# A change to a kernel

A Trainium2 kernel in Tile. Each change is traced through the code before it is run; then its result is given, and at the end why.

## The inputs

From the reference program:

~~~python
D_MODEL = 1024
BATCH = 1
SEQ = 2048
DEPTH = 2
GRID_W = 64
CTX_LEN = 256
D_CHUNK = D_MODEL // 4
D_ATTN = D_MODEL // 2
D_LRU = D_MODEL // 4
D_MIX = D_CHUNK + D_ATTN + D_LRU
CHUNK = 128
A_GROUPS = 4
A_GDIM = D_CHUNK // A_GROUPS
HEAD_DIM = 64
N_HEADS = D_ATTN // HEAD_DIM
N_KV_HEADS = N_HEADS // 4
GQA_GROUP = N_HEADS // N_KV_HEADS
D_KV = N_KV_HEADS * HEAD_DIM
Q_BLOCK = 128
ROPE_THETA = 10000.0
LRU_BLOCKS = 4
LRU_BDIM = D_LRU // LRU_BLOCKS
CONV_W = 4
LRU_C = 8.0
N_DIR = 2
IN_SPLITS = (D_CHUNK, D_CHUNK, D_CHUNK,
             D_ATTN, D_KV, D_KV, D_ATTN,
             D_LRU, D_LRU)
IN_OFFSETS = tuple(int(s) for s in np.cumsum(IN_SPLITS)[:-1])
D_IN = int(sum(IN_SPLITS))
ALPHA = (2.0 * DEPTH) ** 0.25
BETA = (8.0 * DEPTH) ** -0.25
LN_EPS = 1e-6
RMS_EPS = 1e-6
kernel_name = "hybrid_parallel_groups_dit_block"
_first_inputs = setup_inputs
_narrow_inputs = setup_inputs
~~~

The reference program's inputs, by name, type and shape:

~~~text
x: float32 [1, 2048, 1024]
c: float32 [1, 1024]
ctx: float32 [1, 256, 1024]
c_ctx: float32 [1024]
w_ada: float32 [2, 1024, 3072]
b_ada: float32 [2, 3072]
w_in: float32 [2, 1024, 2560]
a_norm_g: float32 [2, 256]
a_norm_b: float32 [2, 256]
a_ws: float32 [2, 4, 128, 128]
a_bs: float32 [2, 4, 128]
q_norm_g: float32 [2, 64]
k_norm_g: float32 [2, 64]
conv_w: float32 [2, 4, 256]
conv_b: float32 [2, 256]
lru_wr: float32 [2, 2, 4, 64, 64]
lru_br: float32 [2, 2, 256]
lru_wi: float32 [2, 2, 4, 64, 64]
lru_bi: float32 [2, 2, 256]
lru_lam: float32 [2, 2, 256]
w_o: float32 [2, 1024, 1024]
ln_g: float32 [2, 1024]
ln_b: float32 [2, 1024]
~~~

## The kernel

This version passes the check below. Parts that the changes do not touch are left out, as marked.

~~~python
import math
from contextlib import ExitStack
import concourse.bass as bass
import concourse.tile as tile
from concourse import mybir
from concourse._compat import with_exitstack
F32 = mybir.dt.float32
F16 = mybir.dt.float16
BF16 = mybir.dt.bfloat16
I32 = mybir.dt.int32
AF = mybir.ActivationFunctionType
OP = mybir.AluOpType
AX = mybir.AxisListType.X
PSUM = bass.MemoryType.PSUM
DRAM = bass.MemoryType.DRAM
D = 1024
KC = 8
SEQ = 2048
CTX = 256
TB = 256
NB = 1 + SEQ // TB
# ... lines 22 to 27 left out
def rows_bcast(src, n, parts=128):
    return bass.AP(tensor=src.tensor, offset=src.offset, ap=[[0, parts], [1, n]])
@with_exitstack
def tile_hybrid_groups(
    ctx: ExitStack, tc: tile.TileContext,
    x, c, ctxt, c_ctx, w_ada, b_ada, w_in, a_norm_g, a_norm_b, a_ws, a_bs,
    q_norm_g, k_norm_g, conv_w, conv_b, lru_wr, lru_br, lru_wi, lru_bi, lru_lam,
    w_o, ln_g, ln_b, rope, out,
):
    nc = tc.nc
    DEPTH = w_in.shape[0]
    V, S, G, T = nc.vector, nc.scalar, nc.gpsimd, nc.tensor
# ... lines 40 to 53 stand in the diff
    x1_d = dr.tile([SEQ, D], F32, name="x1_d")
    c1_d = dr.tile([CTX, D], F32, name="c1_d")
    KK = cst.tile([128, 2, NKT, 128], F16, name="KK")
# ... lines 57 to 101 stand in the diff
        wh = pool.tile([128, KC, w], F16, name=f"wh_{g}")
        wl = pool.tile([128, KC, w], F16, name=f"wl_{g}")
        Wt[l][g] = (wh, wl)
        for k in range(KC):
            wf = stage()
            nc.sync.dma_start(wf, w_in[l, k * 128:(k + 1) * 128, c0:c0 + w])
            if k % 2:
                S.activation(wh[:, k], wf, AF.Copy, scale=WS)
            else:
                G.tensor_scalar(wh[:, k], wf, WS, 1.0, op0=OP.mult, op1=OP.mult)
            V.scalar_tensor_tensor(wl[:, k], wf, WS, wh[:, k], op0=OP.mult, op1=OP.subtract)
            yield
    Wt = [{} for _ in range(DEPTH)]
    def pump(gens, n):
        while n and gens:
            try:
                next(gens[0])
                n -= 1
            except StopIteration:
                gens.pop(0)
    def layer(l):
        last = l == DEPTH - 1
        x_src = x[0] if l == 0 else x1_d
        c_src = ctxt[0] if l == 0 else c1_d
        x_dst = out[0] if last else x1_d
# ... lines 127 to 132 stand in the diff
        lp = lctx.enter_context(tc.tile_pool(name=f"lp{l}", bufs=1))
        hbl = [None, None]
        hbc = lp.tile([128, 2], F32, name="hbc")
        def z_phase():
            st = ExitStack()
# ... lines 138 to 215 stand in the diff
                cnt[0] += 1
                return zp.tile([128, 512], F32, name="wf", tag=t, bufs=2 if t in ("gt1", "lra", "sag") else 1)
            order = ["cc", "ag", "kv", "uv", "bg"]
            def ada_gate():
                for h in range(2):
                    ps = pp.tile([2, 512], F32, name="gtp", tag="zps", bufs=4)
                    c0 = 2 * D + h * 512
                    for k in range(KC):
                        w = zp.tile([128, 512], F32, name="wga", tag="xm", bufs=2)
                        nc.sync.dma_start(w, w_ada[l, k * 128:(k + 1) * 128, c0:c0 + 512])
                        yield
                        T.matmul(ps, vcs[:, k], w, start=(k == 0), stop=(k == KC - 1))
                    bt = zp.tile([2, 512], F32, name="gbt", tag="sbg")
# ... lines 229 to 238 stand in the diff
                n = TB
                rx = rxb[b]
                xr = zp.tile([128, 2, n], F32, name="xr", tag="xr")
                for cc in range(2):
                    V.tensor_scalar(xr[:, cc], rx[:, cc, 0:n], pc[:, 12 + cc:13 + cc], pc[:, 20 + cc:21 + cc],
# ... lines 244 to 254 left out
                for d in range(2):
                    gt = []
# ... lines 257 to 273 left out
                    th = zp.tile([128, 2, n], F32, name="th", tag="th")
                    S.activation(th, r, AF.Tanh)
                    a = zp.tile([128, 2, n], F32, name="lra", tag="lra", bufs=2)
                    S.activation(a, r, AF.Exp, scale=-1.0)
                    S.activation(r, a, AF.Square)
                    V.scalar_tensor_tensor(th, r, 1.0, th, op0=OP.add, op1=OP.mult)
                    S.activation(th, th, AF.Sqrt)
                    G.tensor_tensor(ig, ig, xr, op=OP.mult)
# ... lines 282 to 288 stand in the diff
                                                 0.0 if b == 0 else hfl[cc], op0=OP.mult, op1=OP.add)
                            hfl[cc] = hc[:, cc:cc + 1]
                        V.tensor_copy(hc, h[:, :, n - 1])
                        if full(b):
# ... lines 293 to 307 left out
            xT = {}
            side = []
            def start(g):
                if next(g, 0) is None:
                    side.append(g)
# ... lines 313 to 315 left out
                        side.remove(g)
            def prep(b):
                ci = 0 if b else 1
# ... lines 319 to 339 stand in the diff
                                     scale=adaT[l][1][:, k, ci:ci + 1])
                    ks = slice(2 * k2, 2 * k2 + 2)
                    G.tensor_scalar(xh[:, ks], xm, 1.0, 1.0, op0=OP.mult, op1=OP.mult)
                    V.tensor_tensor(xl[:, ks], xm, xh[:, ks], op=OP.subtract)
                xT[b] = (xh, xl)
            def nat(xT_b, t, g, c0=0):
                xh, xl = xT_b
# ... lines 347 to 349 left out
                ts = slice(t * 128, (t + 1) * 128)
# ... lines 351 to 355 left out
            def gmlp(b, uv, sag):
# ... lines 357 to 363 left out
                for t in range(2):
                    V.tensor_scalar(uv[:, t, 256:512], uv[:, t, 256:512], mv[:, t, 0:1], rv[:, t:t + 1],
                                    op0=OP.subtract, op1=OP.mult)
# ... lines 367 to 375 stand in the diff
                    yield
                ga = pp.tile([128, 4, 2, 64], F32, name="ga", tag="zps", bufs=4)
                for g in range(4):
                    gs = slice(g * 64, (g + 1) * 64)
                    T.matmul(ga[:, g], wsh[:, g], vh[:, :, gs], start=True, stop=False)
                    T.matmul(ga[:, g], wsh[:, g], vl[:, :, gs], start=False, stop=False)
                    T.matmul(ga[:, g], wsl[:, g], vh[:, :, gs], start=False, stop=True)
                for g in range(4):
                    gs = slice(g * 64, (g + 1) * 64)
                    V.scalar_tensor_tensor(sag[:, :, gs], ga[:, g], bs[:, g:g + 1], sag[:, :, gs],
                                           op0=OP.add, op1=OP.mult)
                yield
                yield
                yt = pp.tile([128, 2, n], F32, name="yt", tag="tr", bufs=2)
# ... lines 390 to 396 stand in the diff
            def heads(b, qk, ss):
                h0 = 0 if full(b) else 8
                nh = 10 - h0
# ... lines 400 to 407 left out
                for t in range(2):
# ... lines 409 to 411 left out
                    t1 = zp.tile([128, 10, 64], F32, name="t1", tag="t1")
# ... lines 413 to 416 left out
                    else:
                        rp = zp.tile([128, 2, 64], F32, name="rp", tag="rp")
                        r0 = (b - 1) * TB + t * 128
# ... lines 420 to 425 left out
                        t2 = zp.tile([128, 10, 64], F32, name="t2", tag="t2")
# ... lines 427 to 448 left out
                for t in range(2):
                    yield
                    kt = 2 * b + t
                    ts = slice(t * 128, (t + 1) * 128)
# ... lines 453 to 464 left out
                if full(b):
                    nc.sync.dma_start(QSd[b], QS)
            def block(b, bi):
                xh, xl = xTb = xT.pop(b)
                if bi + 1 < NB:
# ... lines 470 to 476 stand in the diff
                    cs = slice(cc * 128, (cc + 1) * 128)
                    for k in range(KC):
                        T.matmul(ps, wh[:, k, cs], xh[:, k], start=(k == 0), stop=False)
                        T.matmul(ps, wh[:, k, cs], xl[:, k], start=False, stop=False)
                        T.matmul(ps, wl[:, k, cs], xh[:, k], start=False, stop=(k == KC - 1))
# ... lines 482 to 485 left out
                    if cc == 1:
                        if b <= 1:
                            V.memset(rx[:, :, 0:2], 0.0)
                        else:
                            V.tensor_copy(rx[:, :, 0:2], rxb[b - 1][:, :, n:n + 2])
# ... lines 491 to 497 stand in the diff
                    if cc % 2:
                        tick()
                if full(b):
                    nc.sync.dma_start(LRd[b][1], sg)
                qk = [zp.tile([128, 10, 64], F32, name=f"qk{t}", tag="qk", bufs=2) for t in range(2)]
                ss = zp.tile([128, 2, 10], F32, name="ss", tag="ss")
                if full(b):
                    sag = zp.tile([128, 2, 256], F32, name="sag", tag="sag", bufs=2)
# ... lines 506 to 513 left out
                for t in range(2):
                    kt = 2 * b + t
                    c0 = 0 if full(b) else 256
# ... lines 517 to 528 left out
                if full(b):
# ... lines 530 to 535 left out
                    for t in range(2):
                        sbg = zp.tile([128, 512], F32, name="sbg", tag="sbg")
                        ps = nat(xTb, t, "bg")
                        S.activation(sbg, ps, AF.Silu, scale=IW)
                        nc.sync.dma_start(SBd[b][:, t], sbg)
# ... lines 541 to 547 stand in the diff
                    block(b, bi)
                    while bi + 1 < NB and border[bi + 1] not in xT:
                        tick()
# ... lines 551 to 560 stand in the diff
                        nc.sync.dma_start(lr[:, 0:3], LRd[b][0:3, :, cc].rearrange("a p t -> p a t"))
                        hb = lr[:, 2]
                    else:
                        nc.sync.dma_start(lr, LRd[b][:, :, cc].rearrange("a p t -> p a t"))
                        hb = p.tile([128, TB], F32, name="hb", tag=f"hb{cc}", bufs=2)
                        V.tensor_tensor_scan(hb[:, ::-1], lr[:, 2, ::-1], lr[:, 3, ::-1], hbl[cc],
                                             op0=OP.mult, op1=OP.add)
# ... lines 568 to 582 stand in the diff
            def wo_prep():
                for k in range(KC):
                    wf = p.tile([128, D], F32, name="wof", tag="xw", bufs=2)
                    nc.sync.dma_start(wf, w_o[l, k * 128:(k + 1) * 128])
                    yield
                    S.activation(OH[:, k], wf, AF.Copy, scale=WS)
                    V.scalar_tensor_tensor(OL[:, k], wf, WS, OH[:, k], op0=OP.mult, op1=OP.subtract)
                    yield
# ... lines 591 to 604 left out
            blk, sbs, yas = {}, {}, {}
            def load(b):
                QS = p.tile([128, 8, TB], F16, name="aQS", tag="aQS", bufs=2)
                nc.sync.dma_start(QS, QSd[b])
                QB = p.tile([65, 8, TB], F16, name="aQB", tag="aQB", bufs=2)
# ... lines 610 to 612 left out
                sb = p.tile([128, 2, 512], F32, name="asb", tag="asb", bufs=2)
                nc.sync.dma_start(sb, SBd[b])
                sbs[b] = sb
# ... lines 616 to 622 stand in the diff
                    load(b)
                QS, QB = blk[b]
                kv = h // 4
                nk = CTX + SEQ if b else CTX
                mz = MZ[u % 3]
                for t in range(2):
                    pm = p.tile([128, 5], F32, name="pm", tag="pm", bufs=4)
                    i = 0
                    for k0 in range(0, nk, 512):
                        w = min(512, nk - k0)
                        ps = pp.tile([128, 512], F32, name="sps", tag="sps", bufs=3)
# ... lines 634 to 637 left out
                        if i < 5 or t == 0:
                            yield
                    V.tensor_reduce(mz[:, t, 64:65], pm[:, :i], axis=AX, op=OP.max, negate=True)
                for _ in range(5):
                    yield
                mp = pp.tile([65, TB], F32, name="mp", tag="sps", bufs=3)
# ... lines 644 to 696 stand in the diff
                b, h = units[u]
                QS, QB = blk[b]
                kv = h // 4
# ... lines 700 to 714 left out
            def attend(u, j):
# ... lines 716 to 722 left out
                for i in range(2):
                    kt = 2 * j + i
                    for t in range(2):
                        ts = slice(t * 128, (t + 1) * 128)
# ... lines 727 to 744 left out
                for t in range(2):
                    hs = slice(h * 64, (h + 1) * 64)
                    V.scalar_tensor_tensor(yB[:, t, hs], ol[:, t], rc[:, t:t + 1], sb[:, t, hs],
                                           op0=OP.mult, op1=OP.mult)
                if h == 7:
                    wos.append(wo(b))
            def wo(b):
# ... lines 752 to 764 stand in the diff
                            T.transpose(ps[:, i, t * 128:(t + 1) * 128], yB[:, t, cc * 128:(cc + 1) * 128], idF)
                    cs = slice(2 * c2, 2 * c2 + 2)
                    S.activation(yt[:, 0, cs], ps, AF.Copy, scale=ysc(b))
                    V.scalar_tensor_tensor(yt[:, 1, cs], ps, ysc(b), yt[:, 0, cs], op0=OP.mult, op1=OP.subtract)
                    yield
                    yield
                def chunk(hl, k, ts):
                    if k < 2:
# ... lines 773 to 779 stand in the diff
                    nc.scalar.dma_start(xt, src[ts])
                    r = p.tile([128, D], F32, name="r", tag="r", bufs=2)
# ... lines 782 to 788 stand in the diff
                            T.matmul(ps, chunk(1, k, ts), OH[:, k, ns], start=False, stop=(k == 5))
                            if k != 5:
                                yield
                        V.tensor_tensor(r[:, ns], ps, gB[:, ci, ns], op=OP.mult)
                        V.scalar_tensor_tensor(r[:, ns], xt[:, ns], ALPHA, r[:, ns], op0=OP.mult, op1=OP.add)
# ... lines 794 to 801 left out
                    V.tensor_scalar(nm, mv[:, 0:1], rv, -1.0, op0=OP.mult, op1=OP.mult)
                    S.activation(r, r, AF.Identity, bias=nm, scale=rv)
                    G.tensor_tensor(r, r, lng, op=OP.mult)
# ... lines 805 to 811 stand in the diff
            mx = [maxp(u) for u in range(len(units))]
            def upto(u):
                while len(units) - len(mx) <= u and mx:
                    try:
                        next(mx[0])
                    except StopIteration:
                        mx.pop(0)
            fill = []
# ... lines 820 to 826 stand in the diff
                        yield
                rights.close()
                for a in prep:
                    yield
# ... lines 831 to 837 stand in the diff
                                                                        tag="xw", bufs=2)):
# ... lines 839 to 844 stand in the diff
                for s in range(len(steps) + LAG):
                    if s < len(steps):
# ... lines 847 to 850 left out
                        if len(units) - len(mx) < u + LOOK:
                            due += 16.0 / 9
                            n = int(due)
                            due -= n
                            pump(mx, n)
# ... lines 856 to 872 stand in the diff
_INS = ['x', 'c', 'ctx', 'c_ctx', 'w_ada', 'b_ada', 'w_in', 'a_norm_g', 'a_norm_b', 'a_ws', 'a_bs',
        'q_norm_g', 'k_norm_g', 'conv_w', 'conv_b', 'lru_wr', 'lru_br', 'lru_wi', 'lru_bi', 'lru_lam',
        'w_o', 'ln_g', 'ln_b']
_OUTS = [((1, 2048, 1024), 'float32')]
def rope_table(n=SEQ, grid_w=64, theta=10000.0, nf=16):
# ... lines 878 to 881 left out
    for half, idx in enumerate((pos // grid_w, pos % grid_w)):
        ang = idx.astype(np.float32)[:, None] * inv
# ... lines 884 to 887 left out
def kernel(**inputs):
# ... lines 889 to 895 left out
    for name in _INS + ["rope"]:
        a = rope_table() if name == "rope" else _np.ascontiguousarray(inputs[name])
        arrays[f"in_{name}_dram"] = a
        args.append(nc.dram_tensor(f"in_{name}_dram", a.shape, _mybir.dt.from_np(a.dtype), kind="ExternalInput").ap())
    for i, (shape, dtype) in enumerate(_OUTS):
        dt = _mybir.dt.from_np(_np.dtype(dtype))
        args.append(nc.dram_tensor(f"out_{i}_dram", shape, dt, kind="ExternalOutput").ap())
# ... lines 903 to 906 left out
~~~

## The check

Each version is built for the chip and then run in the instruction-level simulator with its race detector on. The run must end, and the outputs must be finite and agree with the reference within bounds. A version can fail by a data race, a semaphore race, a deadlock, NaN or inf, wrong values, a read of memory that it has not written, or a refusal by the build. The simulator fills memory that was never written with NaN and refuses most reads of bytes that still belong to an earlier tile. Tile gives a tile its slot at its first write; tiles of one tag take their slots in the order in which the code first writes them, while other ready work may be reordered; a deadlock over slots is found when the kernel is built.

## Change 1, to the kernel above

~~~diff
--- before.py
+++ after.py
@@ -40,14 +40,8 @@
     cst = ctx.enter_context(tc.tile_pool(name="cst", bufs=1))
     dr = ctx.enter_context(tc.tile_pool(name="dr", bufs=1, space=DRAM))
     idF = cst.tile([128, 128], F32, name="idF")
-    with tc.tile_pool(name="io", bufs=1) as p:
-        iot = p.tile([128, 128], I32, name="iot")
-        G.iota(iot, pattern=[[1, 128]], base=0, channel_multiplier=-1)
-        V.tensor_scalar(idF, iot, 0.0, None, op0=OP.is_equal)
     idH = cst.tile([128, 128], F16, name="idH")
-    V.tensor_copy(idH, idF)
     nhalf = cst.tile([128, 32], F32, name="nhalf")
-    V.memset(nhalf, -0.5)
     vcs = cst.tile([128, KC, 2], F32, name="vcs")
     adaT = [[cst.tile([128, KC, 2], F32, name=f"adaT{l}{j}") for j in range(2)] for l in range(DEPTH)]
     gate_d = [dr.tile([2, D], F32, name=f"gate_d{l}") for l in range(DEPTH)]
@@ -57,45 +51,53 @@
     KB = cst.tile([65, 2, NKT, 128], F16, name="KB")
     VX = cst.tile([128, NKT, 2, 130], F16, name="VX")
     MZ = [cst.tile([128, 2, 65], F16, name=f"MZ{i}") for i in range(3)]
-    V.memset(KB[64:65], 1.0)
-    V.memset(VX[:, :, :, 128:129], 1.0)
-    for m in MZ:
-        V.memset(m, 0.0)
     def rsq(pool, dst, src, scale, eps, n):
         t = pool.tile([128, n], F32, name="rsq_t", tag=f"rsq{n}", bufs=2)
         G.tensor_scalar(t, src, scale, eps, op0=OP.mult, op1=OP.add)
         G.tensor_tensor(dst, t, nhalf[:, :n], op=OP.pow)
-    with tc.tile_pool(name="c0", bufs=1) as p, tc.tile_pool(name="c0p", bufs=1, space=PSUM) as pp:
-        craw = p.tile([16, 128], F32, name="craw")
-        nc.sync.dma_start(craw[0:8], c.rearrange("o (k p) -> (o k) p", p=128))
-        nc.sync.dma_start(craw[8:16], c_ctx.rearrange("(k p) -> k p", p=128))
-        S.activation(craw, craw, AF.Silu)
-        cps = pp.tile([128, 2, KC], F32, name="cps")
-        T.transpose(cps.rearrange("p i k -> p (i k)"), craw, idF[:16, :16])
-        V.tensor_copy(vcs, cps.rearrange("p i k -> p k i"))
-    def ada(l, js):
-        with tc.tile_pool(name=f"ada{l}_{js[0]}", bufs=1, reuse_waits="tile") as p, \
-                tc.tile_pool(name=f"adap{l}_{js[0]}", bufs=1, space=PSUM, reuse_waits="tile") as pp:
-            for j in js:
-                acc = pp.tile([2, 2, 512], F32, name="acc", tag="acc", bufs=2)
+    def consts_late():
+        V.memset(nhalf, -0.5)
+        V.tensor_copy(idH, idF)
+        V.memset(VX[:, :, :, 128:129], 1.0)
+        for m in MZ:
+            V.memset(m, 0.0)
+        G.memset(KB[64:65], 1.0)
+    def ada_start():
+        with tc.tile_pool(name="c0", bufs=1) as p, tc.tile_pool(name="c0p", bufs=1, space=PSUM) as pp:
+            craw = p.tile([16, 128], F32, name="craw")
+            nc.scalar.dma_start(craw[0:8], c.rearrange("o (k p) -> (o k) p", p=128))
+            nc.scalar.dma_start(craw[8:16], c_ctx.rearrange("(k p) -> k p", p=128))
+            ws = []
+            for j in range(2):
                 for k in range(KC):
-                    w = p.tile([128, 2, 512], F32, name="wada", tag="wada", bufs=4)
-                    nc.sync.dma_start(w, w_ada[l, k * 128:(k + 1) * 128, j * D:(j + 1) * D]
+                    w = p.tile([128, 2, 512], F32, name=f"wada{j}{k}")
+                    nc.sync.dma_start(w, w_ada[0, k * 128:(k + 1) * 128, j * D:(j + 1) * D]
                                       .rearrange("p (a b) -> p a b", b=512))
+                    ws.append(w)
+            bts = []
+            for j in range(2):
+                bt = p.tile([2, D], F32, name=f"bt{j}")
+                nc.scalar.dma_start(bt, rows_bcast(b_ada[0, j * D:(j + 1) * D], D, 2))
+                bts.append(bt)
+            iot = p.tile([128, 128], I32, name="iot")
+            G.iota(iot, pattern=[[1, 128]], base=0, channel_multiplier=-1)
+            V.tensor_scalar(idF, iot, 0.0, None, op0=OP.is_equal)
+            S.activation(craw, craw, AF.Silu)
+            cps = pp.tile([128, 2, KC], F32, name="cps")
+            T.transpose(cps.rearrange("p i k -> p (i k)"), craw, idF[:16, :16])
+            V.tensor_copy(vcs, cps.rearrange("p i k -> p k i"))
+            for j in range(2):
+                acc = pp.tile([2, 2, 512], F32, name=f"acc{j}")
+                for k in range(KC):
                     for n in range(2):
-                        T.matmul(acc[:, n], vcs[:, k], w[:, n], start=(k == 0), stop=(k == KC - 1))
-                bt = p.tile([2, D], F32, name="bt", tag="bt", bufs=2)
-                nc.scalar.dma_start(bt, rows_bcast(b_ada[l, j * D:(j + 1) * D], D, 2))
-                row = p.tile([2, D], F32, name="row", tag="row", bufs=2)
-                V.scalar_tensor_tensor(row, acc.rearrange("p a b -> p (a b)"), 1.0 if j == 1 else 0.0,
-                                       bt, op0=OP.add, op1=OP.add)
-                if j == 2:
-                    nc.sync.dma_start(gate_d[l], row)
-                else:
-                    tp = pp.tile([128, KC, 2], F32, name="tp", tag="tp", bufs=2)
-                    for k in range(KC):
-                        T.transpose(tp[:, k], row[:, k * 128:(k + 1) * 128], idF[:2, :2])
-                    V.tensor_copy(adaT[l][j], tp)
+                        T.matmul(acc[:, n], vcs[:, k], ws[j * KC + k][:, n], start=(k == 0), stop=(k == KC - 1))
+                row = p.tile([2, D], F32, name=f"row{j}")
+                V.scalar_tensor_tensor(row, acc.rearrange("p a b -> p (a b)"), float(j), bts[j],
+                                       op0=OP.add, op1=OP.add)
+                tp = pp.tile([128, KC, 2], F32, name=f"tp{j}")
+                for k in range(KC):
+                    T.transpose(tp[:, k], row[:, k * 128:(k + 1) * 128], idF[:2, :2])
+                V.tensor_copy(adaT[0][j], tp)
     GRP = {"uv": (0, 512), "ag": (512, 512), "kv": (1024, 512), "bg": (1536, 512), "cc": (2048, 512)}
     def load_w(l, g, pool, stage):
         c0, w = GRP[g]
@@ -127,6 +129,7 @@
         QSd = [dr.tile([128, 8, TB], F16, name=f"QSd{l}_{b}") for b in range(NB)]
         SBd = [dr.tile([128, 2, 512], F32, name=f"SBd{l}_{b}") for b in range(NB)]
         YAd = [dr.tile([128, 2, 2, TB], F16, name=f"YAd{l}_{b}") for b in range(NB)]
+        YCd = [dr.tile([128, 2, 2, TB], F16, name=f"YCd{l}_{b}") for b in range(NB)]
         LRd = [dr.tile([4, 128, 2, TB], F32, name=f"LRd{l}_{b}") for b in range(NB)]
         full = lambda b: b > 0 or not last
         ysc = lambda b: 2.0 ** -4 if b else 2.0 ** -8
@@ -138,78 +141,7 @@
             wp = st.enter_context(tc.tile_pool(name=f"zw{l}", bufs=1, reuse_waits="tile"))
             zp = st.enter_context(tc.tile_pool(name=f"zp{l}", bufs=1, reuse_waits="tile"))
             pp = st.enter_context(tc.tile_pool(name=f"zps{l}", bufs=1, space=PSUM, reuse_waits="tile"))
-            prow = wp.tile([22, 128], F32, name="prow")
-            nc.scalar.dma_start(prow[0:4], lru_lam[l].rearrange("d (a p) -> (d a) p", p=128))
-            nc.scalar.dma_start(prow[4:8], lru_br[l].rearrange("d (a p) -> (d a) p", p=128))
-            nc.scalar.dma_start(prow[8:12], lru_bi[l].rearrange("d (a p) -> (d a) p", p=128))
-            nc.scalar.dma_start(prow[12:20], conv_w[l].rearrange("d (a p) -> (d a) p", p=128))
-            nc.scalar.dma_start(prow[20:22], conv_b[l].rearrange("(a p) -> a p", p=128))
-            tps = pp.tile([128, 512], F32, name="tps", tag="tr", bufs=2)
-            T.transpose(tps[:, 0:22], prow, idF[:22, :22])
-            pc = wp.tile([128, 22], F32, name="pc")
-            V.tensor_copy(pc, tps[:, 0:22])
-            sp = wp.tile([128, 4], F32, name="sp")
-            t0 = wp.tile([128, 4], F32, name="t0")
-            t1 = wp.tile([128, 4], F32, name="t1")
-            t2 = wp.tile([128, 4], F32, name="t2")
-            t3 = wp.tile([128, 4], F32, name="t3")
-            S.activation(t0, pc[:, 0:4], AF.Abs)
-            S.activation(t0, t0, AF.Exp, scale=-1.0)
-            V.tensor_scalar(t1, t0, 2.0, None, op0=OP.add)
-            V.reciprocal(t1, t1)
-            V.tensor_tensor(t1, t1, t0, op=OP.mult)
-            V.tensor_tensor(t2, t1, t1, op=OP.mult)
-            V.memset(t3, 1.0 / 17)
-            for i in range(7, -1, -1):
-                V.tensor_tensor(t3, t3, t2, op=OP.mult)
-                V.tensor_scalar(t3, t3, 1.0 / (2 * i + 1), None, op0=OP.add)
-            V.tensor_tensor(t3, t3, t1, op=OP.mult)
-            V.tensor_scalar(t3, t3, 2.0, None, op0=OP.mult)
-            V.tensor_scalar(t0, pc[:, 0:4], -1.0, 0.0, op0=OP.mult, op1=OP.max)
-            V.tensor_tensor(t3, t3, t0, op=OP.add)
-            V.tensor_scalar(sp, t3, 8.0, None, op0=OP.mult)
-            lwf = zp.tile([128, 2, 2, 2, 128], F32, name="lwf", tag="xn", bufs=2)
-            V.memset(lwf, 0.0)
-            for gi, src in enumerate((lru_wr, lru_wi)):
-                for d in range(2):
-                    for hb in range(2):
-                        nc.scalar.dma_start(
-                            lwf[hb * 64:(hb + 1) * 64, d, gi, :, hb * 64:(hb + 1) * 64],
-                            src[l, d].rearrange("(a h) i j -> h i a j", h=2)[hb])
-            lwh = wp.tile([128, 2, 2, 2, 128], F16, name="lwh")
-            V.tensor_copy(lwh, lwf)
-            lwl = wp.tile([128, 2, 2, 2, 128], F16, name="lwl")
-            V.tensor_tensor(lwl, lwf, lwh, op=OP.subtract)
-            wsf = zp.tile([128, 4, 128], F32, name="wsf", tag="xm", bufs=2)
-            nc.scalar.dma_start(wsf, a_ws[l].rearrange("g p q -> p g q"))
-            wsp = pp.tile([128, 512], F32, name="wsp", tag="tr", bufs=2)
-            for g in range(4):
-                T.transpose(wsp[:, g * 128:(g + 1) * 128], wsf[:, g], idF)
-            wsh = wp.tile([128, 4, 128], F16, name="wsh")
-            V.tensor_copy(wsh.rearrange("p g q -> p (g q)"), wsp)
-            wsl = wp.tile([128, 4, 128], F16, name="wsl")
-            V.tensor_tensor(wsl.rearrange("p g q -> p (g q)"), wsp, wsh.rearrange("p g q -> p (g q)"),
-                            op=OP.subtract)
-            bsr = wp.tile([4, 128], F32, name="bsr")
-            nc.scalar.dma_start(bsr, a_bs[l])
-            bsp = pp.tile([128, 512], F32, name="bsp", tag="tr", bufs=2)
-            T.transpose(bsp[:, 0:4], bsr, idF[:4, :4])
-            bs = wp.tile([128, 4], F32, name="bs")
-            V.tensor_copy(bs, bsp[:, 0:4])
-            ang = wp.tile([128, 256], F32, name="ang")
-            nc.scalar.dma_start(ang, rows_bcast(a_norm_g[l], 256))
-            anb = wp.tile([128, 256], F32, name="anb")
-            nc.scalar.dma_start(anb, rows_bcast(a_norm_b[l], 256))
-            gqk = wp.tile([128, 2, 64], F32, name="gqk")
-            nc.scalar.dma_start(gqk[:, 0], rows_bcast(q_norm_g[l], 64))
-            nc.scalar.dma_start(gqk[:, 1], rows_bcast(k_norm_g[l], 64))
-            V.tensor_scalar(gqk[:, 0], gqk[:, 0], 0.125, None, op0=OP.mult)
-            gsw = wp.tile([128, 2, 2, 2, 16], F32, name="gsw")
-            gq5 = gqk.rearrange("p a (h s f) -> p a h s f", h=2, s=2)
-            for a in range(2):
-                for s in range(2):
-                    V.tensor_copy(gsw[:, a, :, s], gq5[:, a, :, 1 - s])
-            stg = ["gt0", "gt1", "lra", "th", "xr", "hf", "sag", "sg", "sbg"]
+            stg = ["gt0", "gt1", "lra", "th", "xr", "sag", "sbg"]
             cnt = [0]
             def stage():
                 t = stg[cnt[0] % len(stg)]
@@ -229,10 +161,79 @@
                     nc.sync.dma_start(bt, rows_bcast(b_ada[l, c0:c0 + 512], 512, 2))
                     V.tensor_tensor(bt, bt, ps, op=OP.add)
                     nc.sync.dma_start(gate_d[l][:, h * 512:(h + 1) * 512], bt)
-            for i, g in enumerate(order):
-                if g not in Wt[l]:
-                    pump([load_w(l, g, wp, stage)], 100)
             W = Wt[l]
+            pc = sp = lwh = lwl = wsh = wsl = bs = ang = anb = gqk = gsw = None
+            def setup():
+                nonlocal pc, sp, lwh, lwl, wsh, wsl, bs, ang, anb, gqk, gsw
+                prow = zp.tile([26, 128], F32, name="prow", tag="xm", bufs=2)
+                nc.scalar.dma_start(prow[0:4], lru_lam[l].rearrange("d (a p) -> (d a) p", p=128))
+                nc.scalar.dma_start(prow[4:8], lru_br[l].rearrange("d (a p) -> (d a) p", p=128))
+                nc.scalar.dma_start(prow[8:12], lru_bi[l].rearrange("d (a p) -> (d a) p", p=128))
+                nc.scalar.dma_start(prow[12:20], conv_w[l].rearrange("d (a p) -> (d a) p", p=128))
+                nc.scalar.dma_start(prow[20:22], conv_b[l].rearrange("(a p) -> a p", p=128))
+                nc.scalar.dma_start(prow[22:26], a_bs[l])
+                gqk = wp.tile([128, 2, 64], F32, name="gqk")
+                nc.scalar.dma_start(gqk[:, 0], rows_bcast(q_norm_g[l], 64))
+                nc.scalar.dma_start(gqk[:, 1], rows_bcast(k_norm_g[l], 64))
+                ang = wp.tile([128, 256], F32, name="ang")
+                nc.scalar.dma_start(ang, rows_bcast(a_norm_g[l], 256))
+                anb = wp.tile([128, 256], F32, name="anb")
+                nc.scalar.dma_start(anb, rows_bcast(a_norm_b[l], 256))
+                lwh = wp.tile([128, 2, 2, 2, 128], F16, name="lwh")
+                lwl = wp.tile([128, 2, 2, 2, 128], F16, name="lwl")
+                for d in range(2):
+                    lwf = zp.tile([128, 2, 2, 128], F32, name="lwf", tag="xm", bufs=2)
+                    V.memset(lwf, 0.0)
+                    for gi, src in enumerate((lru_wr, lru_wi)):
+                        for hb in range(2):
+                            nc.scalar.dma_start(
+                                lwf[hb * 64:(hb + 1) * 64, gi, :, hb * 64:(hb + 1) * 64],
+                                src[l, d].rearrange("(a h) i j -> h i a j", h=2)[hb])
+                    V.tensor_copy(lwh[:, d], lwf)
+                    V.tensor_tensor(lwl[:, d], lwf, lwh[:, d], op=OP.subtract)
+                wsf = zp.tile([128, 4, 128], F32, name="wsf", tag="xm", bufs=2)
+                nc.scalar.dma_start(wsf, a_ws[l].rearrange("g p q -> p g q"))
+                yield
+                tps = pp.tile([128, 512], F32, name="tps", tag="tr", bufs=2)
+                T.transpose(tps[:, 0:26], prow, idF[:26, :26])
+                pc = wp.tile([128, 26], F32, name="pc")
+                V.tensor_copy(pc, tps[:, 0:26])
+                bs = pc[:, 22:26]
+                V.tensor_scalar(gqk[:, 0], gqk[:, 0], 0.125, None, op0=OP.mult)
+                gsw = wp.tile([128, 2, 2, 2, 16], F32, name="gsw")
+                gq5 = gqk.rearrange("p a (h s f) -> p a h s f", h=2, s=2)
+                for a in range(2):
+                    for s in range(2):
+                        V.tensor_copy(gsw[:, a, :, s], gq5[:, a, :, 1 - s])
+                sp = wp.tile([128, 4], F32, name="sp")
+                t0 = wp.tile([128, 4], F32, name="t0")
+                t1 = wp.tile([128, 4], F32, name="t1")
+                t2 = wp.tile([128, 4], F32, name="t2")
+                t3 = wp.tile([128, 4], F32, name="t3")
+                S.activation(t0, pc[:, 0:4], AF.Abs)
+                S.activation(t0, t0, AF.Exp, scale=-1.0)
+                V.tensor_scalar(t1, t0, 2.0, None, op0=OP.add)
+                V.reciprocal(t1, t1)
+                V.tensor_tensor(t1, t1, t0, op=OP.mult)
+                V.tensor_tensor(t2, t1, t1, op=OP.mult)
+                V.memset(t3, 1.0 / 17)
+                for i in range(7, -1, -1):
+                    V.tensor_tensor(t3, t3, t2, op=OP.mult)
+                    V.tensor_scalar(t3, t3, 1.0 / (2 * i + 1), None, op0=OP.add)
+                V.tensor_tensor(t3, t3, t1, op=OP.mult)
+                V.tensor_scalar(t3, t3, 2.0, None, op0=OP.mult)
+                V.tensor_scalar(t0, pc[:, 0:4], -1.0, 0.0, op0=OP.mult, op1=OP.max)
+                V.tensor_tensor(t3, t3, t0, op=OP.add)
+                V.tensor_scalar(sp, t3, 8.0, None, op0=OP.mult)
+                yield
+                wsp = pp.tile([128, 512], F32, name="wsp", tag="tr", bufs=2)
+                for g in range(4):
+                    T.transpose(wsp[:, g * 128:(g + 1) * 128], wsf[:, g], idF)
+                wsh = wp.tile([128, 4, 128], F16, name="wsh")
+                V.tensor_copy(wsh.rearrange("p g q -> p (g q)"), wsp)
+                wsl = wp.tile([128, 4, 128], F16, name="wsl")
+                V.tensor_tensor(wsl.rearrange("p g q -> p (g q)"), wsp, wsh.rearrange("p g q -> p (g q)"),
+                                op=OP.subtract)
             rxb = [None] * NB
             hfl = [None, None]
             def lru(b):
@@ -282,7 +283,7 @@
                     bx = ig
                     V.tensor_tensor(bx, th, ig, op=OP.mult)
                     if d == 0:
-                        h = zp.tile([128, 2, n], F32, name="hf", tag="hf")
+                        h = r
                         hc = zp.tile([128, 2], F32, name="hc", tag="hc", bufs=2)
                         for cc in range(2):
                             V.tensor_tensor_scan(h[:, cc], a[:, cc], bx[:, cc],
@@ -319,21 +320,25 @@
                 src = x_src[(b - 1) * TB:b * TB] if b else c_src
                 xh = zp.tile([128, KC, n], F16, name="xh", tag="xh", bufs=2)
                 xl = zp.tile([128, KC, n], F16, name="xl", tag="xl", bufs=2)
-                xn = []
-                for t in range(2):
-                    xt = zp.tile([128, D], F32, name="xn", tag="xn", bufs=2)
-                    nc.sync.dma_start(xt, src[t * 128:(t + 1) * 128])
-                    xn.append(xt)
+                xn = {}
+                def xload(h):
+                    for t in range(2):
+                        xt = zp.tile([128, 512], F32, name="xn", tag="xn", bufs=3)
+                        nc.sync.dma_start(xt, src[t * 128:(t + 1) * 128, h * 512:(h + 1) * 512])
+                        xn[t, h] = xt
+                xload(0)
                 yield
                 yield
                 for k2 in range(KC // 2):
                     yield
+                    if k2 == 1:
+                        xload(1)
                     tr = pp.tile([128, 2, n], F32, name="tr", tag="tr", bufs=2)
                     xm = zp.tile([128, 2, n], F32, name="xm", tag="xm", bufs=2)
                     for i in range(2):
                         k = 2 * k2 + i
                         for t in range(2):
-                            T.transpose(tr[:, i, t * 128:(t + 1) * 128], xn[t][:, k * 128:(k + 1) * 128], idF)
+                            T.transpose(tr[:, i, t * 128:(t + 1) * 128], xn[t, k // 4][:, k % 4 * 128:(k % 4 + 1) * 128], idF)
                     for i in range(2):
                         k = 2 * k2 + i
                         S.activation(xm[:, i], tr[:, i], AF.Identity, bias=adaT[l][0][:, k, ci:ci + 1],
@@ -367,9 +372,9 @@
                 vv = uv[:, :, 256:512]
                 G.tensor_tensor(vv, vv, ang[:, None, :].to_broadcast([128, 2, 256]), op=OP.mult)
                 G.tensor_tensor(vv, vv, anb[:, None, :].to_broadcast([128, 2, 256]), op=OP.add)
-                vh = zp.tile([128, 2, 256], F16, name="vh", tag="vh")
+                vhl = zp.tile([128, 2, 2, 256], F16, name="vhl", tag="vhl")
+                vh, vl = vhl[:, 0], vhl[:, 1]
                 G.tensor_scalar(vh, vv, 1.0, 1.0, op0=OP.mult, op1=OP.mult)
-                vl = zp.tile([128, 2, 256], F16, name="vl", tag="vl")
                 V.tensor_tensor(vl, vv, vh, op=OP.subtract)
                 G.tensor_tensor(sag, sag, uv[:, :, 0:256], op=OP.mult)
                 for _ in range(3):
@@ -390,7 +395,7 @@
                 for cc in range(2):
                     for t in range(2):
                         T.transpose(yt[:, cc, t * 128:(t + 1) * 128], sag[:, t, cc * 128:(cc + 1) * 128], idF)
-                ya = zp.tile([128, 2, 2, n], F16, name="ya", tag="ya")
+                ya = zp.tile([128, 2, 2, n], F16, name="ya", tag="vhl")
                 S.activation(ya[:, 0], yt, AF.Copy, scale=ysc(b))
                 V.scalar_tensor_tensor(ya[:, 1], yt, ysc(b), ya[:, 0], op0=OP.mult, op1=OP.subtract)
                 nc.sync.dma_start(YAd[b], ya)
@@ -470,7 +475,7 @@
                     start(prep(border[bi + 1]))
                 rx = zp.tile([128, 2, n + 3], F32, name="rx", tag="rx", bufs=2)
                 rxb[b] = rx
-                sg = zp.tile([128, 2, n], F32, name="sg", tag="sg")
+                sg = zp.tile([128, 2, n], F32, name="sg", tag="sbg")
                 wh, wl = W["cc"]
                 for cc in range(4 if full(b) else 2):
                     ps = pp.tile([128, n], F32, name="cps", tag="zc", bufs=2)
@@ -491,7 +496,7 @@
                             V.tensor_copy(rxb[b - 1][:, :, n + 2:n + 3], rx[:, :, 2:3])
                         if b == 0 or b == NB - 1:
                             V.memset(rx[:, :, n + 2:n + 3], 0.0)
-                        if bi == 1 - full(0):
+                        if bi == 1:
                             start(lru(0))
                         if b >= 2:
                             start(lru(b - 1))
@@ -541,7 +546,14 @@
                         tick()
             border = list(range(NB)) if full(0) else [1, 0] + list(range(2, NB))
             with tc.manual_schedule(engines={nc.tensor.engine}):
-                pump([prep(border[0])], 100)
+                if border[0] in xpre:
+                    xT[border[0]] = xpre.pop(border[0])
+                else:
+                    pump([prep(border[0])], 100)
+                for g in order:
+                    if g not in Wt[l]:
+                        pump([load_w(l, g, wp, stage)], 100)
+                start(setup())
                 for bi, b in enumerate(border):
                     if l == 0 and bi == 1:
                         start(ada_gate())
@@ -551,10 +563,9 @@
                 while side:
                     tick()
             st.close()
-        def lru_back(p, YC):
+        def lru_back(p):
             order = ([0] if full(0) else []) + list(range(NB - 1, 0, -1))
             for b in order:
-                bs_ = slice(b * TB, (b + 1) * TB)
                 for cc in range(2):
                     lr = p.tile([128, 4, TB], F32, name="lr", tag="lr", bufs=2)
                     if b == 0:
@@ -568,15 +579,15 @@
                         hbl[cc] = hb[:, 0:1]
                     G.tensor_tensor(lr[:, 0], lr[:, 0], hb, op=OP.add)
                     G.tensor_tensor(lr[:, 0], lr[:, 0], lr[:, 1], op=OP.mult)
-                    S.activation(YC[:, 0, cc, bs_], lr[:, 0], AF.Copy, scale=ysc(b))
-                    V.scalar_tensor_tensor(YC[:, 1, cc, bs_], lr[:, 0], ysc(b), YC[:, 0, cc, bs_],
-                                           op0=OP.mult, op1=OP.subtract)
+                    yc = p.tile([128, 2, TB], F16, name="yc", tag="yc", bufs=2)
+                    S.activation(yc[:, 0], lr[:, 0], AF.Copy, scale=ysc(b))
+                    V.scalar_tensor_tensor(yc[:, 1], lr[:, 0], ysc(b), yc[:, 0], op0=OP.mult, op1=OP.subtract)
+                    nc.sync.dma_start(YCd[b][:, :, cc], yc)
                     yield
         def att_phase():
             st = ExitStack()
             p = st.enter_context(tc.tile_pool(name=f"ap{l}", bufs=1, reuse_waits="tile"))
             wp = st.enter_context(tc.tile_pool(name=f"aw{l}", bufs=1, reuse_waits="tile"))
-            YC = wp.tile([128, 2, 2, CTX + SEQ], F16, name="YC")
             pp = st.enter_context(tc.tile_pool(name=f"aps{l}", bufs=1, space=PSUM, reuse_waits="tile"))
             OH = wp.tile([128, KC, D], F16, name="OH")
             OL = wp.tile([128, KC, D], F16, name="OL")
@@ -616,7 +627,9 @@
             def load_ya(b):
                 ya = p.tile([128, 2, 2, TB], F16, name="aya", tag="aya", bufs=2)
                 nc.sync.dma_start(ya, YAd[b])
-                yas[b] = ya
+                yc = p.tile([128, 2, 2, TB], F16, name="ayc", tag="ayc", bufs=2)
+                nc.sync.dma_start(yc, YCd[b])
+                yas[b] = (ya, yc)
             def maxp(u):
                 b, h = units[u]
                 if h == 0:
@@ -644,53 +657,53 @@
                 for t in range(2):
                     T.matmul(mp[:, t * 128:(t + 1) * 128], mz[:, t], idH, start=True, stop=True)
                 S.copy(QB[64:65, h], mp[64:65])
-            def ada_dve(l2):
-                one = p.tile([128, 1], F32, name="one", tag="one")
-                V.memset(one, 1.0)
+            def ada_pe(l2):
                 for j in (1, 0, 2):
-                    nci = 1 if (j == 2 and l2 == DEPTH - 1) else 2
-                    gt = p.tile([128, 2, KC], F32, name="agt", tag="agt")
                     for h in range(2):
                         c0 = j * D + h * 512
-                        acc = p.tile([128, 2, 512], F32, name="acc", tag="acc")
+                        acc = pp.tile([2, 512], F32, name="acc", tag="mm", bufs=1)
+                        brow = p.tile([128, 512], F32, name="brow", tag="brow")[0:2]
+                        nc.sync.dma_start(brow, rows_bcast(b_ada[l2, c0:c0 + 512], 512, 2))
                         for k in range(KC):
-                            w = p.tile([128, 512], F32, name="wad", tag="xw", bufs=2)
+                            w = p.tile([128, 512], F32, name="wad", tag="wad", bufs=3)
                             nc.sync.dma_start(w, w_ada[l2, k * 128:(k + 1) * 128, c0:c0 + 512])
                             yield
-                            for i in range(nci):
-                                if k == 0:
-                                    V.tensor_scalar(acc[:, i], w, vcs[:, k, i:i + 1], None, op0=OP.mult)
-                                else:
-                                    V.scalar_tensor_tensor(acc[:, i], w, vcs[:, k, i:i + 1], acc[:, i],
-                                                           op0=OP.mult, op1=OP.add)
-                                yield
-                        brow = p.tile([1, 512], F32, name="brow", tag="brow")
-                        nc.sync.dma_start(brow, rows_bcast(b_ada[l2, c0:c0 + 512], 512, 1))
-                        for _ in range(5):
-                            yield
-                        tp = pp.tile([128, 2, 4], F32, name="atp", tag="sps", bufs=3)
-                        for i in range(nci):
-                            for k in range(4):
-                                ks = slice(k * 128, (k + 1) * 128)
-                                T.matmul(tp[:, i, k:k + 1], acc[:, i, ks], one, start=True, stop=False)
-                                T.matmul(tp[:, i, k:k + 1], brow[:, ks], one[0:1], start=False, stop=True)
-                        hs = slice(4 * h, 4 * h + 4)
-                        if j < 2:
-                            V.tensor_scalar(adaT[l2][j][:, hs], tp.rearrange("p i k -> p k i"), float(j), None,
-                                            op0=OP.add)
-                        else:
-                            V.tensor_copy(gt[:, 0:nci, hs], tp[:, 0:nci])
-                        yield
-                    if j < 2:
-                        continue
+                            T.matmul(acc, vcs[:, k], w, start=(k == 0), stop=(k == KC - 1))
+                        V.scalar_tensor_tensor(brow, acc, float(j == 1), brow, op0=OP.add, op1=OP.add)
+                        if j == 2:
+                            nc.sync.dma_start(gate_d[l2][:, h * 512:(h + 1) * 512], brow)
+                            continue
+                        yield
+                        yield
+                        tp = pp.tile([128, 4, 2], F32, name="atp", tag="sps", bufs=3)
+                        for k in range(4):
+                            T.transpose(tp[:, k], brow[:, k * 128:(k + 1) * 128], idF[:2, :2])
+                        V.tensor_copy(adaT[l2][j][:, 4 * h:4 * h + 4], tp)
+            def prep_ahead(l2, b, pool):
+                xh = pool.tile([128, KC, TB], F16, name="xhp")
+                xl = pool.tile([128, KC, TB], F16, name="xlp")
+                for t in range(2):
+                    ts = slice(t * 128, (t + 1) * 128)
+                    xt = p.tile([128, D], F32, name="pxn", tag="pxn")
+                    r0 = (b - 1) * TB + t * 128
+                    nc.sync.dma_start(xt, x1_d[r0:r0 + 128])
                     for _ in range(4):
                         yield
-                    gp = pp.tile([16, 128], F32, name="agp", tag="sps", bufs=3)
-                    T.transpose(gp[0:8 * nci], gt[:, 0:nci].rearrange("p i k -> p (i k)"), idF)
-                    gs = p.tile([16, 128], F32, name="ags", tag="ags")
-                    V.tensor_copy(gs[0:8 * nci], gp[0:8 * nci])
-                    nc.sync.dma_start(gate_d[l2][0:nci].rearrange("i (k q) -> (i k) q", q=128), gs[0:8 * nci])
-                    yield
+                    for q in range(2):
+                        tr = pp.tile([128, 4, 128], F32, name="ptr", tag="sps", bufs=3)
+                        xm = p.tile([128, 4, 128], F32, name="pxm", tag="pxm")
+                        for i in range(4):
+                            k = 4 * q + i
+                            T.transpose(tr[:, i], xt[:, k * 128:(k + 1) * 128], idF)
+                        for i in range(4):
+                            k = 4 * q + i
+                            S.activation(xm[:, i], tr[:, i], AF.Identity, bias=adaT[l2][0][:, k, 0:1],
+                                         scale=adaT[l2][1][:, k, 0:1])
+                        ks = slice(4 * q, 4 * q + 4)
+                        G.tensor_scalar(xh[:, ks, ts], xm, 1.0, 1.0, op0=OP.mult, op1=OP.mult)
+                        V.tensor_tensor(xl[:, ks, ts], xm, xh[:, ks, ts], op=OP.subtract)
+                        yield
+                xpre[b] = (xh, xl)
             yBs = {}
             pvs, pls = {}, {}
             def scores(u, j):
@@ -752,13 +765,18 @@
                 yB = yBs.pop(b)
                 blk.pop(b)
                 sbs.pop(b)
-                ya = yas.pop(b)
+                ya, yc = yas.pop(b)
                 ci = 0 if b else 1
                 src = x_src[(b - 1) * TB:b * TB] if b else c_src
                 dst = x_dst[(b - 1) * TB:b * TB] if b else c1_d
                 yt = p.tile([128, 2, 4, TB], F16, name="yt", tag="yt", bufs=1)
+                def ptile(shape, name):
+                    if not tail[0]:
+                        return pp.tile(shape, F32, name=name, tag="mm", bufs=1)
+                    tail[0] += 1
+                    return pp.tile(shape, F32, name=name, tag="sps", bufs=3)
                 for c2 in range(2):
-                    ps = pp.tile([128, 2, TB], F32, name="ytp", tag="mm", bufs=1)
+                    ps = ptile([128, 2, TB], "ytp")
                     for i in range(2):
                         for t in range(2):
                             cc = 2 * c2 + i
@@ -773,7 +791,7 @@
                         return ya[:, hl, k, ts]
                     if k < 6:
                         return yt[:, hl, k - 2, ts]
-                    return YC[:, hl, k - 6, b * TB + ts.start:b * TB + ts.stop]
+                    return yc[:, hl, k - 6, ts]
                 for t in range(2):
                     ts = slice(t * 128, (t + 1) * 128)
                     xt = p.tile([128, D], F32, name="xt", tag="xw", bufs=2)
@@ -782,7 +800,7 @@
                     st6 = p.tile([128, 2, 6], F32, name="st6", tag="st6", bufs=2)
                     for nh in range(2):
                         ns = slice(nh * 512, (nh + 1) * 512)
-                        ps = pp.tile([128, 512], F32, name="wops", tag="mm", bufs=1)
+                        ps = ptile([128, 512], "wops")
                         for k in (0, 1, 6, 7, 2, 3, 4, 5):
                             T.matmul(ps, chunk(0, k, ts), OH[:, k, ns], start=(k == 0), stop=False)
                             T.matmul(ps, chunk(0, k, ts), OL[:, k, ns], start=False, stop=False)
@@ -805,7 +823,10 @@
                     G.tensor_tensor(r, r, lnb, op=OP.add)
                     nc.scalar.dma_start(dst[ts], r)
                     yield
+                done.add(b)
+            done = set()
             wos = []
+            tail = [0]
             LAG = 3
             LOOK = 2
             steps = [(u, j) for u, (b, h) in enumerate(units) for j in range(NKT // 2 if b else 1)]
@@ -820,7 +841,7 @@
             rights = ExitStack()
             lrp = rights.enter_context(tc.tile_pool(name=f"lr{l}", bufs=1, side="right", reuse_waits="tile"))
             def fill_main():
-                back, prep = lru_back(lrp, YC), wo_prep()
+                back, prep = lru_back(lrp), wo_prep()
                 for a in back:
                     yield
                     if next(prep, None) is None:
@@ -831,7 +852,9 @@
                 if not last:
                     wpool = wst.enter_context(tc.tile_pool(name=f"wpre{l}", bufs=1, side="right",
                                                            reuse_waits="tile"))
-                    for a in ada_dve(l + 1):
+                    while adas or 1 not in done:
+                        yield
+                    for a in prep_ahead(l + 1, 1, wpool):
                         yield
                     for g in PRE:
                         for a in load_w(l + 1, g, wpool, lambda: p.tile([128, 512], F32, name="wfp",
@@ -839,6 +862,7 @@
                             yield
                             yield
             fill = [fill_main()]
+            adas = [] if last else [ada_pe(l + 1)]
             with tc.manual_schedule(engines={nc.tensor.engine}):
                 upto(1)
                 due = 0.0
@@ -856,17 +880,24 @@
                     if s >= LAG:
                         attend(*steps[s - LAG])
                     pump(wos, 1)
-                    if s % 3 or s < 60:
+                    pump(adas, 1)
+                    if s == 70:
+                        pump(adas, 1000)
+                    if s < 60 or (s > 120 and s % 3):
                         pump(fill, 1)
                 pump(fill, 1000)
+                tail[0] = 1
                 pump(wos, 1000)
             st.close()
         z_phase()
         wst.close()
         att_phase()
     PRE = ("cc", "ag")
+    xpre = {}
     wst = ExitStack()
-    ada(0, (0, 1))
+    with tc.manual_schedule(engines={nc.tensor.engine, nc.sync.engine, nc.scalar.engine}):
+        ada_start()
+    consts_late()
     for l in range(DEPTH):
         with ExitStack() as lctx:
             layer(l)
~~~

### Trace

1. The diff, in order.
- Constants: `idF` moves into `ada_start`. `idH`, `nhalf`, `VX`, `MZ` and `KB[64:65]` move to `consts_late`.
- `ada_start`: 16 separate weight tiles; PSUM `cps`, `acc0/1`, `tp0/1`; manual order on tensor, sync and scalar.
- `YCd` in DRAM replaces SBUF `YC`.
- z_phase: setup becomes a generator; `prow`, `lwf` and `wsf` take tag `xm`. `hf` becomes `h = r`. `xn` is halved, bufs=3. `vhl` holds vh, vl and ya. `sg` takes tag `sbg`. `lru(0)` starts at `bi == 1`. `prep` runs before weight loading.
- att_phase: `ayc` load, `ada_pe` on tag `mm`, `prep_ahead`, `xpre`, `done`, `tail`, new pump gates.

2. `ada_start`, PSUM and order. `cps` takes 1 bank, each `acc` of [2,2,512] fp32 is 4096 B = 2 banks, and each `tp` takes 1: 1+4+2 = 7 of 8. The Trainium skill's PSUM page puts a bank at 2 KiB, and each `acc[:, n]` is exactly one bank with its own start. The scalar order is craw loads, bt loads, Silu: no later producer is needed. `idF` is written before the first transpose. `row{j}` adds `float(j)`, matching the old scale row. SBUF is 20×4096 plus small tiles, released before layer 0. Closed.

3. Late constants: `nhalf`, `idH`, `VX`, `MZ` and `KB` are first read in layers, and `consts_late()` is traced before the loop. `G.memset` writes SBUF, legal for GpSimd.

4. Setup on `xm`, bufs=2. First writes: prow and lwf(d=0) take the two slots, and lwf(d=1) needs whichever of them is free first. At worst its memset waits for the prow transpose, which comes after the first yield. Can PE fail to reach it? PE order after `start(setup())`: block cc=0 and cc=1 matmuls (tag `zc`, two slots), then `tick()` at cc=1 runs `T.transpose(tps...)`. Those matmuls need W, xT and `zc`, none behind lwf. V is not manually ordered, so the waiting memset need not stop ready work. By then at the latest lwf(1) proceeds, wsf takes a freed slot, and the second tick transposes wsf. No cycle.

5. Are setup values present before use? Setup is first in `side`. Border[0] is full in both layers (0, then 1), giving ticks at cc=1 and cc=3. After two ticks `pc, bs, gsw, sp, wsh, wsl` are traced; gmlp and heads start later. `lru(0)` used to start at bi=0 in layer 0, where `pc` could be None; it now starts at bi=1. `bs = pc[:, 22:26]` matches `prow[22:26]`. The body of tick is partly left out, but its visible removal fits one step for every generator.

6. rx has bufs=2: rx(0), rx(1), then rx(2) reuses rx(0)'s slot. `lru(0)` starts in block 1 at cc=1 and reads `rxb[0]` in the opening of its body, before rx(2) is written. Its halo columns come from block 0's memsets. `lru(1)` starts in block 2, keeping the carry order.

7. `h = r`: r's last printed read is `V.scalar_tensor_tensor(th, r, 1.0, th...)`; the scan then writes h from a and bx. Nothing printed reads the old r. The carry is copied to `hc`, so the next gate tile may reuse the slot once the store is done.

8. xn: xload(0) takes slots 0,1. At k2=1, xload(1) takes slot 2 and then waits for slot 0, whose last readers are the k=2,3 transposes in this same segment. k2=2 reads `xn[t, 1]`, since 4//4 = 1. The last, k=7, reads columns 384:512. No loop.

9. vhl, bufs=1: could gmlp(b+1) write vhl before gmlp(b) writes ya? From vh to ya there are 3+2 = 5 yields. A block contains at least the six ticks that prep needs (two opening yields and four loop yields), so successive vhl writes are at least 6 apart. ya is traced first.

10. sg and sbg: sg is written at cc=2,3 and a tick precedes its store. `gbt` may be traced in that tick. Its DMA then waits for the sg store, which needs only earlier work; sync is not manual in z_phase, so the store can go ahead.

11. `ada_pe` on `mm`, bufs=1: acc is held over seven yields, from its k=0 matmul to its k=7 matmul. A wo tile traced between would wait for acc's final matmul, later on PE: a deadlock. Yields total 4×10+2×8 = 56, one per step, and s=70 drains the rest. The first wo of a nine-step-per-unit block comes at step 71+LAG = 74. Unit order is left out. Block 0 first would have run wo near s=10, before `OH` was filled in the passing version, so block 0 is not first. Closed.

12. `prep_ahead` waits on `adas` empty and `1 in done`. wo(1) starts near 74 with 42 yields, ending near 116; fill resumes after 120, with hundreds of pumps left. It reads x1_d rows 0:256 after their stores are traced. xpre[1] keeps the [128,KC,TB] layout with ci=0, and layer 1 has border[0] = 1. `wst` stays open through z_phase.

13. YCd: `YCd[b][:, :, cc]` is [128,2,256], as is yc; the reload index `yc[:, hl, k - 6, ts]` matches. lru_back writes block 1 last, within about 36 pumps, all under s<60. The call of `load_ya` is left out; if it comes before about s=36 for block 1, it would read unwritten DRAM. It is separate from `load` and serves only wo at 74, so nothing printed shows an early call.

14. Space in z layer 1: xhp+xlp add 8192 B; hf, sg, ya and the xn cut remove 4×2048 = 8192, and prow and bsr go too. In att: wad 6144 + pxn 4096 + pxm 2048 + brow 2048 + ayc 4096 = 18432 against YC 18432; acc, old brow and ags (about 6.6 KiB) go, xhp/xlp add 8192. Net growth is near 1.5 KiB; the total cannot be formed.

15. Tail: `ptile` moves wo to `sps` after scores end; each tile is consumed in order.

16. No fault follows from the printed lines. The riskiest access is acc on the single `mm` slot, closed by `if s == 70: pump(adas, 1000)`; the unseen `load_ya` call is the remaining doubt. The forecast is a pass.

Verdict before the run: it passes the check (chance of passing: 80 in 100).

### Result

The version passed the check.

## Why change 1 passed

A near version deadlocked:

~~~text
DeadlockException: Deadlock detected!
Tile pxm_7266 (needed by I-7271, InstActivation from kernel.py::700) is waiting for a slot of tag 'brow' of pool 'ap0' (bufs=1); all of that tag's slots are held by brow_7261.
Tile aQS_9623 (needed by I-9624, InstDMACopy from kernel.py::619) is waiting for a slot of tag 'aQS' (without tag= or offset=, a tile's tag is its name) of pool 'ap0' (bufs=2); all of that tag's slots are held by aQS_5971, aQS_7843.
Tile aQB_9625 (needed by I-9626, InstDMACopy from kernel.py::621) is waiting for a slot of tag 'aQB' (without tag= or offset=, a tile's tag is its name) of pool 'ap0' (bufs=2); all of that tag's slots are held by aQB_5973, aQB_7845.
[cut]
~~~

From that version to this one:

~~~diff
--- before.py
+++ after.py
@@ -692,5 +692,5 @@
                     for q in range(2):
                         tr = pp.tile([128, 4, 128], F32, name="ptr", tag="sps", bufs=3)
-                        xm = p.tile([128, 4, 128], F32, name="pxm", tag="brow")
+                        xm = p.tile([128, 4, 128], F32, name="pxm", tag="pxm")
                         for i in range(4):
                             k = 4 * q + i
@@ -824,4 +824,6 @@
                     nc.scalar.dma_start(dst[ts], r)
                     yield
+                done.add(b)
+            done = set()
             wos = []
             tail = [0]
@@ -851,4 +853,6 @@
                     wpool = wst.enter_context(tc.tile_pool(name=f"wpre{l}", bufs=1, side="right",
                                                            reuse_waits="tile"))
+                    while adas or 1 not in done:
+                        yield
                     for a in prep_ahead(l + 1, 1, wpool):
                         yield
~~~

The easiest place to break is `prep_ahead`, which shares `sps` and the manual PE order with `maxp` and with `ada_pe`. The near version lacked the wait on `adas` and `done`, and gave `pxm` tag `brow`, which has one slot. `fill_main` could therefore reach `prep_ahead` while `ada_pe`, 56 yields long, was unfinished.

The message shows `pxm_7266`, needed by activation I-7271, waiting for the slot held by `brow_7261`. The likely rest of the cycle is this. `brow` is freed only after its accumulation and its later transposes or store. Those matmuls stand behind later PE work. That work needs `sps` slots, and a `ptr` tile keeps one until its activation can write `pxm`. The `aQS` and `aQB` waits look like followers.

In this version `pxm` has its own tag, and `while adas or 1 not in done:` holds `prep_ahead` back until `ada_pe` has ended and `wo(1)` is traced. The same line puts the reads of `adaT[l2]` and of `x1_d` rows 0:256 after their writers. Changing the tag alone would leave the `x1_d` read early, near step 36 against a `wo(1)` that starts near 74 (not run). By the printed pumps the `adaT[l2]` writes are traced just before the reads even then. The one-slot rule comes from the message and `bufs=1`; the PE order comes from `manual_schedule`. Which of the two edits alone clears the deadlock is not run.

On a chip. No chip run of this version is shown, and a pass in the simulator leaves that open.

The trace in hindsight. The forecast was right. Step 12 decided it: it names the `adas` and `done` gate, but never asks what slot `pxm` shares.

False: step 11, "the s=70 call drains the rest", in its words "s=70 drains the rest". With 4×10+2×8 = 56 yields and one pump per step, steps 0 to 55 use them all and step 56 pops the generator, so nothing is left at 70. Step 16 repeats it: "closed by `if s == 70: pump(adas, 1000)`". That call is inert here; the 57 pumps of steps 0 to 56 end `acc` before step 74, since the last matmul is traced after the 56th yield.

Step 6 is too wide in "`lru(0)` starts in block 1 at cc=1": that holds for layer 0. In layer 1 `border` is `[1, 0, ...]`, so `bi == 1` is block 0, and `lru(0)` starts there, still before rx(2) is written.

Step 11's block order, step 5's view of tick and step 13's `load_ya` timing rested on left-out lines. The pass settles the early `load_ya` doubt and the space total for this build.

To carry over. When a new generator is interleaved with another under a manual engine order, check whether they share a single-slot tag and whether a gate puts the producer's last instruction before the consumer's first.
